# A change to a kernel

A Trainium2 kernel in raw Bass. Each change is traced through the code before it is run; then its result is given, and at the end why.

## The inputs

From the reference program:

~~~python
D_MODEL = 1024
BATCH = 1
SEQ = 512
DEPTH = 2
CHUNK = 64
D_MIX = D_MODEL
D_CONV = D_MIX // 2
D_POOL = D_MIX - D_CONV
CONV_HEADS = 8
CONV_WIDTH = 31
POOL_WINDOWS = (2, 4, 8, 16)
N_POOL_GROUPS = len(POOL_WINDOWS)
POOL_GROUP = D_POOL // N_POOL_GROUPS
D_IN = 2 * D_CONV + D_POOL
PEER_HEADS = 8
N_KEYS = 128
N_EXPERTS = N_KEYS * N_KEYS
D_KEY = 256
D_HALF = D_KEY // 2
PEER_TOPK = 16
PEER_BLOCK = 128
EPS = 1e-6
kernel_name = "hybrid_conv_pool_peer_encoder"
_drawn_inputs = setup_inputs
def setup_inputs(seed: int = 0) -> dict:
    key = jax.random.key(seed)
    ks = jax.random.split(key, 24)
    f32 = jnp.float32
    D = D_MODEL
    def nrm(k, shape, scale):
        return jax.random.normal(k, shape, f32) * scale
    return {
        "x": nrm(ks[0], (BATCH, SEQ, D), 1.0),
        "c": nrm(ks[1], (BATCH, D), 1.0),
        "w_ada": nrm(ks[2], (DEPTH, D, 6 * D), 0.5 * D ** -0.5),
        "b_ada": nrm(ks[3], (DEPTH, 6 * D), 0.02),
        "norm1_g": 1.0 + nrm(ks[4], (DEPTH, D), 0.05),
        "norm2_g": 1.0 + nrm(ks[5], (DEPTH, D), 0.05),
        "w_in": nrm(ks[6], (DEPTH, D, D_IN), D ** -0.5),
        "w_out": nrm(ks[7], (DEPTH, D_MIX, D), D_MIX ** -0.5),
        "conv_w": nrm(ks[8], (DEPTH, CONV_WIDTH, D_CONV), CONV_WIDTH ** -0.5),
        "conv_b": nrm(ks[9], (DEPTH, D_CONV), 0.02),
        "conv_ln_g": 1.0 + nrm(ks[10], (DEPTH, D_CONV), 0.05),
        "conv_ln_b": nrm(ks[11], (DEPTH, D_CONV), 0.02),
        "pool_w": nrm(ks[12], (DEPTH, N_POOL_GROUPS, POOL_GROUP, POOL_GROUP), POOL_GROUP ** -0.5),
        "pool_b": nrm(ks[13], (DEPTH, N_POOL_GROUPS, POOL_GROUP), 0.02),
        "pool_scale": 1.0 + nrm(ks[14], (DEPTH, D_POOL), 0.1),
        "peer_wq": nrm(ks[15], (DEPTH, D, PEER_HEADS * D_KEY), D ** -0.5),
        "peer_keys": nrm(ks[16], (DEPTH, PEER_HEADS, 2, N_KEYS, D_HALF), D_HALF ** -0.5),
        "peer_u": nrm(ks[17], (DEPTH, N_EXPERTS, D), D ** -0.5),
        "peer_v": nrm(ks[18], (DEPTH, N_EXPERTS, D), (PEER_HEADS * PEER_TOPK) ** -0.5),
        "final_g": 1.0 + nrm(ks[19], (D,), 0.05),
    }
def setup_inputs(seed=0):
    import zlib
    import numpy as np
    out = dict(_drawn_inputs(seed))
    spreads = {}
    factors = {'norm1_g': 3.355,
     'norm2_g': 8.0,
     'conv_b': 8.0,
     'conv_ln_g': 5.498,
     'conv_ln_b': 8.0,
     'pool_b': 8.0,
     'peer_wq': 2.858,
     'peer_keys': 2.828,
     'peer_u': 3.158,
     'peer_v': 2.842}
    for name, (base, spread) in spreads.items():
        noise = np.random.default_rng([zlib.crc32(name.encode()), seed]).standard_normal(out[name].shape)
        drawn = base * np.exp(spread * noise) if base else spread * noise
        out[name] = __import__('jax').numpy.asarray(drawn.astype(out[name].dtype))
    for name, factor in factors.items():
        out[name] = (out[name] * factor).astype(out[name].dtype)
    return out
~~~

## The kernel

This version passes the check below. Parts that the changes do not touch are left out, as marked.

~~~python
from contextlib import ExitStack
import concourse.bass as bass
from concourse import mybir
ALU = mybir.AluOpType
ACT = mybir.ActivationFunctionType
AX_X = mybir.AxisListType.X
F32 = mybir.dt.float32
F32R = mybir.dt.float32r
F16 = mybir.dt.float16
U32 = mybir.dt.uint32
I32 = mybir.dt.int32
P = 128
LOWEST = -3.4028234e38
GATE_UP = 16384.0
COL_NORM1, COL_NORM2, COL_BADA = 0, 8, 16
COL_CONVB, COL_LNG, COL_LNB, COL_POOLB, COL_POOLS, COL_CONVW = 64, 68, 72, 76, 80, 84
def hybrid_encoder(nc, x_in, c_in, ada_t, win_t, wout_t, wq_t, u_t, v_t, keys_in, poolw_in, small_in,
# ... lines 18 to 20 left out
    KC = D // P
    LAST = DEPTH - 1
    T = x_in.shape[2]
    N_WIN, N_WOUT, N_WQ, N_U, N_V = (w.shape[1] for w in (win_t, wout_t, wq_t, u_t, v_t))
    CONV = N_WIN // 3
    TAPS = 31
    WINDOWS = (2, 4, 8, 16)
    HEADS, TOPK = N_WQ // 2, 16
    SEGS = 2 * HEADS
    TT = T // P
    EPS = 1e-6
    RING = 4
    UPAD, ZPAD = TAPS - 1, max(WINDOWS)
    stages, base = {}, 0
    for name, n in (("win", N_WIN), ("wout", N_WOUT), ("wq", N_WQ), ("u", N_U), ("v", N_V)):
        assert n % RING == 0
        stages[name] = base
        base += n
    CHUNKS = base
# ... lines 40 to 54 stand in the diff
            return ctx.enter_context(nc.sbuf_tensor(name, shape, dt))
        def sem(name):
            return ctx.enter_context(nc.semaphore(name))
        x = sb("x", [P, KC, T])
        h = sb("h", [P, KC, T])
        h_hi = sb("h_hi", [P, KC, T], F32R)
        h_lo = sb("h_lo", [P, KC, T], F32R)
        ring = sb("ring", [P, RING, KC * P])
        w_hi = sb("w_hi", [P, 2, KC * P], F32R)
        w_lo = sb("w_lo", [P, 2, KC * P], F32R)
        v_hi = sb("v_hi", [P, 2, T], F32R)
        v_lo = sb("v_lo", [P, 2, T], F32R)
        norm_tmp = sb("norm_tmp", [P, 4, T])
        scratch = sb("scratch", [P, 32 * T])
        u_pad = sb("u_pad", [P, CONV, UPAD + T])
        z_pad = sb("z_pad", [P, CONV, ZPAD + T])
        keys = sb("keys", [P, SEGS * P])
# ... lines 72 to 78 stand in the diff
        finalg = sb("finalg", [P, KC])
        mod_sum = sb("mod_sum", [P, N_ADA])
        mod = sb("mod", [P, N_ADA])
        coef = sb("coef", [P, 2, KC])
        def part(at, n):
            return scratch[:, at * T:(at + n) * T]
# ... lines 85 to 87 left out
        pooled = part(20, 4).rearrange("p (c t) -> p c t", t=T)
        psum_a = part(24, 3)[:, 0:2 * (ZPAD + T)].rearrange("p (c t) -> p c t", t=ZPAD + T)
        conv_odd = part(27, 1)
        sig = part(28, 2).rearrange("p (c t) -> p c t", t=T)
        poolw = part(30, 1).rearrange("p (g d) -> p g d", d=P)
        iota_i = part(31, 1)[:, 0:P].bitcast(I32)
# ... lines 94 to 103 stand in the diff
        rest = hf[:, 3 * T:8 * T]
        vals = rest[:, 0:256].rearrange("p (s k) -> p s k", k=TOPK)
        idx_u = rest[:, 256:512].bitcast(U32).rearrange("p (s k) -> p s k", k=TOPK)
        idx_f = rest[:, 512:768].rearrange("p (s k) -> p s k", k=TOPK)
        best = rest[:, 768:896].rearrange("p (s k) -> p s k", k=TOPK)
        bj = rest[:, 896:1024].bitcast(U32)
        ja_u = rest[:, 1024:1152].bitcast(U32)
# ... lines 111 to 123 stand in the diff
        x_landed, const_landed, cond_landed = sem("x_landed"), sem("const_landed"), sem("cond_landed")
        small_landed, poolw_landed, keys_landed = sem("small_landed"), sem("poolw_landed"), sem("keys_landed")
        consts_made, cond_ready = sem("consts_made"), sem("cond_ready")
        x_new = sem("x_new")
        squared, summed, var_ready, root_ready = sem("squared"), sem("summed"), sem("var_ready"), sem("root_ready")
        scaled, h_ready = sem("scaled"), sem("h_ready")
        dve_step, act_step, pool_step = sem("dve_step"), sem("act_step"), sem("pool_step")
        coef_ready = sem("coef_ready")
        ada_landed = [sem(f"ada_landed{s}") for s in range(RING)]
        ada_used = [sem(f"ada_used{s}") for s in range(RING)]
        sig_ready, u_ready, z_ready = sem("sig_ready"), sem("u_ready"), sem("z_ready")
        pads_zeroed, pooled_ready, pool_product = sem("pads_zeroed"), sem("pooled_ready"), sem("pool_product")
        conv_ready, centered, ln_squared, normed = sem("conv_ready"), sem("centered"), sem("ln_squared"), sem("normed")
        ln_summed = sem("ln_summed")
        mix_a_ready, mix_b_ready = sem("mix_a_ready"), sem("mix_b_ready")
        hi_ready_h, lo_ready_h = sem("hi_ready_h"), sem("lo_ready_h")
# ... lines 140 to 149 stand in the diff
        out_ready, out_stored = sem("out_ready"), sem("out_stored")
        ROOTS = 3
        def wait_landed(eng, l, first, n):
            eng.wait_ge(tile_landed[n % RING], 16 * ROUNDS * l + 16 * first + 16 * (n // RING) + 16)
        def wait_hi(eng, l, first, n):
            eng.wait_ge(split_hi, CHUNKS * l + RING * first + (n + 1))
        def wait_lo(eng, l, first, n):
            eng.wait_ge(tile_used[n % RING], ROUNDS * l + first + (n // RING) + 2)
        def wait_product(eng, l, first, n):
            eng.wait_ge(chunk_done, CHUNKS * l + RING * first + (n + 3))
        def wait_ada(eng, sems, base, l, s, r):
            eng.wait_ge(sems[s], base * (N_ADA // RING) + base * ADA_ROUNDS * l + base * r + base)
        def settle(eng):
            eng.nop(nofuse=True)
        block = ctx.enter_context(nc.Block())
        @block.sync
        def _(sp):
            sp.dma_start(x[:, :, :], x_in).then_inc(x_landed, 16)
            sp.dma_start(cond[:, :], c_in.to_broadcast([P, D])).then_inc(cond_landed, 16)
            sp.dma_start(finalg[:, :], finalg_in).then_inc(const_landed, 16)
            sp.dma_start(ident[:, :], ident_in).then_inc(const_landed, 16)
            with sp.Fori(0, N_ADA // RING) as r:
                for s in range(RING):
                    sp.wait_ge(ada_used[s], r + 1)
                    sp.dma_start(ada[:, s, :], ada_t[0, RING * r + s]).then_inc(ada_landed[s], 16)
            def load_tile(l, src, i, first, n):
# ... lines 176 to 196 stand in the diff
                    load_tile(l, v_t, s, 0, stages["v"] + s)
                for s in range(RING):
                    sp.wait_ge(ga_stored[s], 16 * (N_U // RING) * l + 16 * (N_U // RING) + 16)
                settle(sp)
                def rounds(start, end, with_ada):
                    with sp.Fori(start, end) as r:
                        for s in range(ADA_STEP if with_ada else 0):
                            wait_ada(sp, ada_used, 1, l, s, r)
                            sp.dma_start(ada[:, s, :], ada_t[(l + 1) % DEPTH, ADA_STEP * r + s]).then_inc(ada_landed[s], 16)
# ... lines 206 to 214 left out
            for k in range(KC):
                sp.wait_ge(out_ready, k + 1)
                sp.dma_start(out[:, k, :], h[:, k, :]).then_inc(out_stored, 16)
            sp.wait_ge(out_stored, 16 * KC)
        @block.tensor
        def _(pe):
# ... lines 221 to 227 stand in the diff
                for k in range(KC):
                    pe.wait_ge(squared, KC * n_norm + (k + 1))
                    mm = pe.matmul(bank[:, 0, :], ones[:, :], sq[:, k, :], start=(k == 0), stop=(k == KC - 1))
                mm.then_inc(summed, 1)
            def product(l, first, n, to):
                b = n % 2
                wait_hi(pe, l, first, n)
# ... lines 235 to 238 left out
                wait_lo(pe, l, first, n)
                for k in range(KC):
                    mm = pe.matmul(to, w_lo[:, b, k * P:(k + 1) * P], h_hi[:, k, :], start=False, stop=(k == KC - 1))
                mm.then_inc(chunk_done, 1)
            with pe.Fori(0, DEPTH) as l:
# ... lines 244 to 254 left out
                for j in range(CONV):
                    pe.wait_ge(conv_ready, CONV * l + (j + 1))
                    mm = pe.matmul(bank[:, 0, :], ones[:, :], conv_y[:, j, :], start=(j == 0), stop=(j == CONV - 1))
                mm.then_inc(ln_summed, 1)
                pe.wait_ge(centered, CONV * l + CONV)
                for j in range(CONV):
                    pe.wait_ge(ln_squared, CONV * l + (j + 1))
                    mm = pe.matmul(bank[:, 0, :], ones[:, :], sq[:, j, :], start=(j == 0), stop=(j == CONV - 1))
                mm.then_inc(ln_summed, 1)
# ... lines 264 to 270 left out
                for n in range(N_WQ):
                    if n >= 6:
                        pe.wait_ge(q_ready, N_WQ * l + (n - 6 + 1))
                    product(l, 0, stages["wq"] + n, bank[:, 2 + n % 6, :])
                pe.wait_ge(q_ready, N_WQ * l + N_WQ)
                pe.wait_ge(keys_landed, 16 * l + 16)
                for a in range(TT):
                    if a >= 2:
                        pe.wait_ge(score_ready, 4 * TT * l + 4 * (a - 1))
                    for s in range(SEGS):
                        mm = pe.matmul(bank[:, 4 * (a % 2) + s // 4, (s % 4) * P:(s % 4 + 1) * P],
                                       q_t[:, s, a * P:(a + 1) * P], keys_v[:, s, :], start=True, stop=True)
                        if s % 4 == 3:
                            mm.then_inc(score_product, 1)
                def up_chunk(r, s):
                    pe.wait_ge(gelu_done, N_U * l + RING * r + s + 1)
# ... lines 287 to 314 stand in the diff
                    b = s % 2
                    wait_hi(pe, l, r, stages["v"] + s)
                    pe.wait_ge(w_ready, N_V * l + RING * r + (s + 1 + RING))
                    for k in list(range(2, KC)) + [0, 1]:
                        if first and k == 0:
                            pe.wait_ge(gelu_done, N_U * l + N_U + 2)
                        for part_w in (v_hi, v_lo):
                            pe.matmul(bank[:, k, :], w_hi[:, b, k * P:(k + 1) * P], part_w[:, b, :],
                                      start=(first and part_w is v_hi), stop=False)
                    wait_lo(pe, l, r, stages["v"] + s)
                    for k in range(KC):
# ... lines 326 to 332 stand in the diff
                    for s in range(RING):
                        down_chunk(r, s)
                for s in range(RING):
                    down_chunk(N_V // RING - 1, s, last=(s == RING - 1))
            sum_squares(2 * DEPTH)
        @block.scalar
        def _(act):
# ... lines 340 to 350 stand in the diff
                act.wait_ge(x_new, x_count)
                for k in range(KC):
                    act.activation(sq[:, k, :], x[:, k, :], ACT.Square).then_inc(squared, 1)
            def root(n_root):
                act.wait_ge(var_ready, n_root + 1)
                act.activation(norm_tmp[:, 1, :], norm_tmp[:, 0, :], ACT.Sqrt).then_inc(root_ready, 1)
            with act.Fori(0, DEPTH) as l:
                def hi(first, n):
                    wait_landed(act, l, first, n)
                    wait_product(act, l, first, n - 2)
                    copy(w_hi[:, n % 2, :], ring[:, n % RING, :]).then_inc(split_hi, 1)
# ... lines 362 to 376 left out
                for n in range(N_WIN):
                    wait_product(act, l, 0, n)
                    if n < 2 * CONV and n % 2 == 0:
# ... lines 380 to 382 left out
                        act.activation(sig[:, j % 2, :], bank[:, 2 + n % 6, :], ACT.Sigmoid).then_inc(sig_ready, 1)
                    if n >= 2 * CONV:
                        copy(z_pad[:, n - 2 * CONV, ZPAD:], bank[:, 2 + n % 6, :]).then_inc(z_ready, 1)
# ... lines 386 to 393 left out
                for j in range(CONV):
                    act.wait_ge(normed, CONV * l + (j + 1))
                    act.activation(mix[:, j, :], conv_y[:, j, :], ACT.Silu, bias=small[:, COL_LNB + j:COL_LNB + j + 1],
                                   scale=small[:, COL_LNG + j:COL_LNG + j + 1]).then_inc(mix_a_ready, 1)
# ... lines 398 to 405 left out
                for n in range(N_WQ):
                    hi(0, stages["wq"] + n + 2)
                    copy(q_t[:, n, :], bank[:, 2 + n % 6, :]).then_inc(q_ready, 1)
                for a in range(TT):
                    for b in range(4):
                        act.wait_ge(score_product, 4 * TT * l + (4 * a + b + 1))
                        copy(scores[:, a, 4 * b:4 * b + 4, :],
                             bank[:, 4 * (a % 2) + b, :].rearrange("p (s k) -> p s k", k=P)).then_inc(score_ready, 1)
                def gelu(r, s):
                    act.wait_ge(ga_stored[s], 16 * (N_U // RING) * l + 16 * r + 16)
                    act.activation(norm_tmp[:, s, :], bank[:, s % 2, :], ACT.Gelu).then_inc(gelu_done, 1)
# ... lines 417 to 452 stand in the diff
                with act.Fori(0, N_V // RING - 1) as r:
                    for s in range(RING):
                        hi(r, stages["v"] + s + 2)
                for s in range(RING - 2):
                    hi(N_V // RING - 1, stages["v"] + s + 2)
            squares(2 * DEPTH, 2 * KC * DEPTH + 1)
            root(ROOTS * DEPTH)
# ... lines 460 to 470 stand in the diff
                settle(pool)
                pool.memset(u_pad[:, :, 0:UPAD], 0.0)
                pool.memset(z_pad[:, :, 0:ZPAD], 0.0)
                pool.memset(psum_a[:, :, 0:ZPAD], 0.0).then_inc(pads_zeroed, 1)
                pool.wait_ge(pads_zeroed, l + 1)
                def lo(first, n):
                    wait_hi(pool, l, first, n)
                    pool.tensor_tensor(w_lo[:, n % 2, :], ring[:, n % RING, :], w_hi[:, n % 2, :].bitcast(F32),
                                       ALU.subtract).then_inc(tile_used[n % RING], 1)
                for n in range(N_WIN):
                    lo(0, n)
                def step(ins):
                    steps[0] += 1
                    ins.then_inc(pool_step, 1)
                    pool.wait_ge(pool_step, STEPS * l + steps[0])
                    settle(pool)
                for g, w in enumerate(WINDOWS):
                    pool.wait_ge(z_ready, CONV * l + (g + 1))
                    src, width = z_pad[:, g, :], 1
                    flip = 0
                    while width < w:
                        dst = psum_a[:, flip, :]
                        step(pool.tensor_tensor(dst[:, ZPAD:], src[:, ZPAD:], src[:, ZPAD - width:ZPAD + T - width], ALU.add))
                        src, width, flip = dst, 2 * width, 1 - flip
                    other = psum_a[:, flip, :]
                    step(pool.tensor_scalar(other[:, ZPAD:], src[:, ZPAD:], 1.0 / w, 0.0, ALU.mult, ALU.add))
                    step(pool.tensor_tensor(other[:, ZPAD:ZPAD + w], src[:, ZPAD:ZPAD + w], inv_count[:, 0:w], ALU.mult))
                    pool.tensor_tensor(pooled[:, g, :], other[:, ZPAD:], z_pad[:, g, ZPAD:], ALU.subtract)\
# ... lines 499 to 512 stand in the diff
            dve.wait_ge(dve_step, 1)
            dve.reciprocal(inv_count[:, :], inv_count[:, :]).then_inc(dve_step, 1)
            dve.wait_ge(dve_step, 2)
            dve.wait_ge(x_landed, 16)
            dve.nop().then_inc(x_new, 1)
            FIRST = 2
            for s in range(RING):
                dve.nop().then_inc(ada_used[s], 1)
            def modulate(s, m):
                dve.scalar_tensor_tensor(ada[:, s, :], ada[:, s, :], 1.0, cond[:, :], ALU.mult, ALU.mult,
                                         accum_out=mod_sum[:, bass.ds(m, 1)]).then_inc(ada_used[s], 1)
# ... lines 524 to 528 left out
            def count(ins):
                steps[0] += 1
                ins.then_inc(dve_step, 1)
            def rstd(l, n_root, to_var):
# ... lines 533 to 535 left out
                def link(ins):
                    count(ins)
                    dve.wait_ge(dve_step, STEPS * l + (FIRST + steps[0]))
# ... lines 539 to 550 left out
            with dve.Fori(0, DEPTH) as l:
                def link(ins):
                    count(ins)
                    dve.wait_ge(dve_step, STEPS * l + (FIRST + steps[0]))
                def lo_h(n_norm, n, col):
                    for k in range(KC):
# ... lines 557 to 562 stand in the diff
                    dve.wait_ge(ada_used[s], rounds_before + (N_ADA // RING + 1))
                link(dve.tensor_tensor(mod[:, :], mod_sum[:, :], small[:, COL_BADA:COL_BADA + N_ADA], ALU.add))
                for which, (col, gain) in enumerate(((KC, COL_NORM1), (4 * KC, COL_NORM2))):
                    dve.scalar_tensor_tensor(coef[:, which, :], mod[:, col:col + KC], 1.0, small[:, gain:gain + KC],
                                             ALU.add, ALU.mult).then_inc(coef_ready, 1)
                dve.wait_ge(coef_ready, 2 * l + 2)
# ... lines 569 to 571 left out
                for j in range(CONV):
# ... lines 573 to 577 left out
                    for k in range(TAPS):
                        w = small[:, COL_CONVW + j * TAPS + k:COL_CONVW + j * TAPS + k + 1]
                        acc = conv_y[:, j, :] if k % 2 == 0 else conv_odd
                        src = u_pad[:, j, k:k + T]
                        if k >= 2:
                            dve.wait_ge(dve_step, STEPS * l + (FIRST + steps[0] - 1))
# ... lines 584 to 589 left out
                    dve.wait_ge(dve_step, STEPS * l + (FIRST + steps[0]))
                    dve.tensor_tensor(conv_y[:, j, :], conv_y[:, j, :], conv_odd, ALU.add).then_inc(conv_ready, 1)
                    dve.wait_ge(conv_ready, CONV * l + (j + 1))
                for g in range(CONV):
                    dve.wait_ge(pool_product, CONV * l + (g + 1))
                    dve.tensor_scalar(mix[:, CONV + g, :], bank[:, 4 + g, :], small[:, COL_POOLB + g:COL_POOLB + g + 1],
                                      small[:, COL_POOLS + g:COL_POOLS + g + 1], ALU.add, ALU.mult).then_inc(mix_b_ready, 1)
                dve.wait_ge(ln_summed, 2 * l + 1)
                for j in range(CONV):
                    dve.scalar_tensor_tensor(conv_y[:, j, :], bank[:, 0, :], -1.0 / (CONV * P), conv_y[:, j, :],
                                             ALU.mult, ALU.add).then_inc(centered, 1)
# ... lines 601 to 603 left out
                for j in range(CONV):
                    dve.tensor_tensor(conv_y[:, j, :], conv_y[:, j, :], r, ALU.mult).then_inc(normed, 1)
# ... lines 606 to 608 left out
                       .then_inc(lo_ready_h, 1)
                for n in range(N_WOUT):
                    wait_product(dve, l, 0, stages["wout"] + n)
                    dve.scalar_tensor_tensor(x[:, n, :], bank[:, 2 + n % 6, :], mod[:, 2 * KC + n:2 * KC + n + 1],
                                             x[:, n, :], ALU.mult, ALU.add).then_inc(x_new, 1)
                norm(l, 2 * l + 1, ROOTS * l + 2, coef[:, 1, :], scaled)
# ... lines 615 to 623 stand in the diff
                    every(n, lambda s: dve.max(v_of(s)[:, 0:8], values(s)))
                    every(n, lambda s: dve.max_index(i_of(s)[:, 0:8], v_of(s)[:, 0:8], values(s)))
                    every(n, lambda s: dve.match_replace(spare(s), v_of(s)[:, 0:8], values(s), LOWEST))
                    every(n, lambda s: dve.max(v_of(s)[:, 8:16], spare(s)))
                    every(n, lambda s: dve.max_index(i_of(s)[:, 8:16], v_of(s)[:, 8:16], spare(s)))
                big_s = big.rearrange("p (s k) -> p s k", k=P)
# ... lines 630 to 639 stand in the diff
                    sc_a = scores[:, a, :, :]
# ... lines 641 to 646 stand in the diff
                    top16(HEADS, lambda s: big_c[:, s, :], lambda s: sc_c[:, s, :], lambda s: best[:, s, :],
                          lambda s: bj_v[:, s, :])
                    count(dve.tensor_scalar(ja_u, bj, 4, None, ALU.logical_shift_right))
                    link(dve.tensor_scalar(jb_u, bj, TOPK - 1, None, ALU.bitwise_and))
                    count(dve.tensor_copy(idx_f[:, :, :], idx_u[:, :, :]))
                    count(dve.tensor_copy(ja_f.rearrange("p s k -> p (s k)"), ja_u))
                    link(dve.tensor_copy(jb_f.rearrange("p s k -> p (s k)"), jb_u))
# ... lines 654 to 690 stand in the diff
                    dve.wait_ge(g_landed[s], 16 * (N_V // RING) * l + 16 * r + 16)
                    dve.tensor_tensor(ga_in[:, s, :], ga_in[:, s, :], g_in[:, s, :], ALU.mult).then_inc(w_step, 1)
                    dve.wait_ge(w_step, 2 * N_V * l + 2 * RING * r + (2 * s + 1))
                    wait_product(dve, l, r, stages["v"] + s - 2)
                    dve.tensor_copy(v_hi[:, b, :], ga_in[:, s, :]).then_inc(w_step, 1)
                    dve.wait_ge(w_step, 2 * N_V * l + 2 * RING * r + (2 * s + 2))
                    dve.tensor_tensor(v_lo[:, b, :], ga_in[:, s, :], v_hi[:, b, :].bitcast(F32), ALU.subtract)\
                       .then_inc(w_ready, 1)
# ... lines 699 to 711 left out
                for k in range(KC):
                    dve.scalar_tensor_tensor(x[:, k, :], bank[:, k, :], mod[:, 5 * KC + k:5 * KC + k + 1],
                                             x[:, k, :], ALU.mult, ALU.add).then_inc(x_new, 1)
# ... lines 715 to 717 left out
def kernel(**inputs):
# ... lines 719 to 723 left out
    KC = D // P
# ... lines 725 to 731 left out
    order = [b for j in range(conv) for b in (conv + j, j)] + list(range(2 * conv, 3 * conv))
# ... lines 733 to 738 left out
        "win_t": tiles(a["w_in"])[:, order],
        "wout_t": tiles(a["w_out"]),
        "wq_t": tiles(a["peer_wq"]),
# ... lines 742 to 762 left out
~~~

## The check

Each version is built for the chip and then run in the instruction-level simulator with its race detector on. The run must end, and the outputs must be finite and agree with the reference within bounds. A version can fail by a data race, a semaphore race, a deadlock, NaN or inf, wrong values, a read of memory that it has not written, or a refusal by the build. The simulator fills memory that was never written with NaN and refuses most reads of bytes that still belong to an earlier tile.

## Change 1, to the kernel above

~~~diff
--- before.py
+++ after.py
@@ -40,15 +40,16 @@
     ROUNDS = CHUNKS // RING
     ADA_STEP = 2
     ADA_ROUNDS = N_ADA // ADA_STEP
-    RETRIEVING = 9 * N_U // 32
-    EARLY, LATE = RETRIEVING + 2 * RING, N_U // 2
-    TOK = T // LATE
-    GTOK = 64
-    GBLOCKS = T // GTOK
-    GCH = GTOK // TOK
-    PER_BANK = 512 // P
+    PICKS = HEADS * TOPK
+    IN_FLIGHT = 32
+    PACE = 3900
+    RETRIEVED = (11, 28, 46, 63)
+    RETRIEVING = -(-RETRIEVED[-1] // RING) * RING
+    ZERO_CHUNKS = 4
+    ZERO_PIECES = N_U // ZERO_CHUNKS
     ga_dram = nc.dram_tensor("ga_scratch", [N_U, P, T], F32, kind="Internal").ap()
-    g_dram = nc.dram_tensor("g_scratch", [GBLOCKS, P, N_U, GTOK], F32, kind="Internal").ap()
+    g_dram = nc.dram_tensor("g_scratch", [N_U, P, T], F32, kind="Internal").ap()
+    g_flat = g_dram.rearrange("c p t -> (c p t)").unsqueeze(1)
     ctx = ExitStack()
     with ctx:
         def sb(name, shape, dt=F32):
@@ -72,7 +73,7 @@
         small = sb("small", [P, COL_CONVW + CONV * TAPS])
         ones = sb("ones", [P, P])
         ident = sb("ident", [P, P])
-        iota_b = sb("iota_b", [P, P], F16)
+        token = sb("token", [P, TT])
         iota_f = sb("iota_f", [P, 16])
         inv_count = sb("inv_count", [P, 16])
         cond = sb("cond", [P, D])
@@ -94,10 +95,10 @@
         ada = part(16, 8).rearrange("p (s c) -> p s c", c=D)
         q_t = part(0, 16).rearrange("p (n t) -> p n t", t=T)
         scores = part(16, 16).rearrange("p (a s k) -> p a s k", a=TT, s=SEGS)
-        g_out = part(0, 32).rearrange("p (b i t) -> p b i t", b=2, t=GTOK)
         ga_in = part(0, RING).rearrange("p (s t) -> p s t", t=T)
         g_in = part(RING, RING).rearrange("p (s t) -> p s t", t=T)
-        i1_t, i2_t, ghi_t, glo_t = (keys[:, n * T:(n + 1) * T] for n in range(4))
+        put_at = keys[:, 0:TT * PICKS].bitcast(U32)
+        put = keys[:, TT * PICKS:2 * TT * PICKS]
         keys_v = keys[:, :].rearrange("p (s k) -> p s k", k=P)
         hf = h[:, :, :].rearrange("p c t -> p (c t)")
         i1_f, i2_f, gate = (hf[:, n * T:(n + 1) * T].rearrange("p (a m) -> p a m", a=TT) for n in range(3))
@@ -111,13 +112,13 @@
         jb_u = rest[:, 1152:1280].bitcast(U32)
         ja_f = rest[:, 1280:1408].rearrange("p (s k) -> p s k", k=TOPK)
         jb_f = rest[:, 1408:1536].rearrange("p (s k) -> p s k", k=TOPK)
-        gsum = rest[:, 1536:1536 + TT * HEADS]
-        ginv = rest[:, 1600:1600 + TT * HEADS]
+        gsum = rest[:, 1536:1536 + HEADS]
+        ginv = rest[:, 1600:1600 + HEADS]
         big = u_pad[:, :, :].rearrange("p c t -> p (c t)")[:, 0:SEGS * P]
         big2 = z_pad[:, :, :].rearrange("p c t -> p (c t)")[:, 0:SEGS * P]
-        hb = hf.bitcast(F16)
-        hot2 = hb[:, 0:2 * TOK * P].rearrange("p (b j i) -> p b j i", b=2, j=TOK)
-        hot1 = hb[:, 2 * TOK * P:6 * TOK * P].rearrange("p (b j q i) -> p b j q i", b=2, j=TOK, q=2)
+        expert = rest[:, 1664:1664 + PICKS]
+        spot = rest[:, 1792:1792 + PICKS]
+        zeros = v_lo[:, 0, :].bitcast(F32)
         bank = ctx.enter_context(nc.psum_tensor("bank", [P, 8, 512], F32))
         tile_landed = [sem(f"tile_landed{s}") for s in range(RING)]
         tile_used = [sem(f"tile_used{s}") for s in range(RING)]
@@ -140,10 +141,9 @@
         q_ready, score_product, score_ready = sem("q_ready"), sem("score_product"), sem("score_ready")
         split_hi, chunk_done, gelu_done = sem("split_hi"), sem("chunk_done"), sem("gelu_done")
         ga_stored = [sem(f"ga_stored{s}") for s in range(RING)]
-        retrieved, exp_done, gate_ready = sem("retrieved"), sem("exp_done"), sem("gate_ready")
-        turned = sem("turned")
-        hot_ready, gate_product, gate_copied = sem("hot_ready"), sem("gate_product"), sem("gate_copied")
-        g_stored = [sem(f"g_stored{b}") for b in range(2)]
+        retrieved, exp_done = sem("retrieved"), sem("exp_done")
+        zeros_made, g_zeroed, put_ready = sem("zeros_made"), sem("g_zeroed"), sem("put_ready")
+        put_landed = [sem(f"put_landed{a}") for a in range(TT)]
         ga_landed = [sem(f"ga_landed{s}") for s in range(RING)]
         g_landed = [sem(f"g_landed{s}") for s in range(RING)]
         w_step, w_ready = sem("w_step"), sem("w_ready")
@@ -176,21 +176,38 @@
                 sp.wait_ge(tile_used[n % RING], ROUNDS * l + first + (n // RING + 1))
                 sp.dma_start(ring[:, n % RING, :], src[l, i]).then_inc(tile_landed[n % RING], 16)
             with sp.Fori(0, DEPTH) as l:
-                for stage, src in (("win", win_t), ("wout", wout_t), ("wq", wq_t), ("u", u_t)):
-                    with sp.Fori(0, src.shape[1] // RING) as r:
-                        for s in range(RING):
-                            load_tile(l, src, RING * r + s, r, stages[stage] + s)
+                def zero(i):
+                    sp.dma_start(g_dram[ZERO_CHUNKS * i:ZERO_CHUNKS * i + ZERO_CHUNKS].rearrange("c p t -> p c t"),
+                                 zeros.unsqueeze(1).to_broadcast([P, ZERO_CHUNKS, T])).then_inc(g_zeroed, 16)
+                for n in range(N_WIN):
+                    load_tile(l, win_t, n, 0, stages["win"] + n)
+                for n in range(RING):
+                    load_tile(l, wout_t, n, 0, stages["wout"] + n)
+                sp.wait_ge(zeros_made, l + 1)
+                sp.wait_ge(w_ready, N_V * l + RING)
+                settle(sp)
+                for i in range(ZERO_PIECES - N_WOUT):
+                    zero(i)
+                for n in range(RING, N_WOUT):
+                    load_tile(l, wout_t, n, 0, stages["wout"] + n)
+                for n in range(N_WQ):
+                    load_tile(l, wq_t, n, 0, stages["wq"] + n)
+                    if n % 2:
+                        zero(ZERO_PIECES - N_WOUT + n // 2)
+                with sp.Fori(0, N_U // RING) as r:
+                    for s in range(RING):
+                        load_tile(l, u_t, RING * r + s, r, stages["u"] + s)
                 def load_back(first, n):
                     c, slot = RING * first + n, n % RING
                     sp.wait_ge(w_ready, N_V * l + RING * first + (n + 1))
                     sp.dma_start(ga_in[:, slot, :], ga_dram[c]).then_inc(ga_landed[slot], 16)
-                    sp.dma_start(g_in[:, slot, :].rearrange("p (b t) -> p b t", t=GTOK),
-                                 g_dram[:, :, c, :].rearrange("b p t -> p b t")).then_inc(g_landed[slot], 16)
+                    sp.dma_start(g_in[:, slot, :], g_dram[c]).then_inc(g_landed[slot], 16)
                 load_tile(l, v_t, 0, 0, stages["v"])
-                for b in range(2):
-                    sp.wait_ge(g_stored[b], 16 * (GBLOCKS // 2) * l + 16 * (GBLOCKS // 2) + 16)
+                for a in range(TT):
+                    sp.wait_ge(put_landed[a], 16 * PICKS * l + 16 * PICKS)
                 for s in range(RING):
                     sp.wait_ge(ga_stored[s], 16 * (N_U // RING) * l + 16 * (N_U // RING - 2) + 16)
+                settle(sp)
                 for n in range(RING - 1):
                     load_back(0, n)
                 for s in range(1, RING):
@@ -221,7 +238,6 @@
             for s in range(RING):
                 pe.nop().then_inc(tile_used[s], 1)
             pe.nop().then_inc(chunk_done, 2)
-            pe.nop().then_inc(gate_product, 2)
             pe.wait_ge(const_landed, 32)
             pe.wait_ge(consts_made, 2)
             def sum_squares(n_norm):
@@ -287,28 +303,7 @@
                     product(l, r, stages["u"] + s, bank[:, s % 2, :])
                 pe.wait_ge(score_ready, 4 * TT * l + 4 * TT)
                 settle(pe)
-                with pe.Fori(0, RETRIEVING // RING + 1) as r:
-                    for s in range(RING):
-                        up_chunk(r, s)
-                pe.wait_ge(gate_ready, l + 1)
-                for n, src in enumerate((i1_f, i2_f, gate)):
-                    for a in range(TT):
-                        mm = pe.transpose(bank[:, 2 + n, a * P:(a + 1) * P], src[:, a, :], ident[:, :])
-                mm.then_inc(turned, 1)
-                for s in range(RING):
-                    up_chunk(RETRIEVING // RING + 1, s)
-                with pe.Fori(0, LATE // RING) as r:
-                    for s in range(RING):
-                        up_chunk(r + EARLY // RING, s)
-                        b = s % 2
-                        pe.wait_ge(hot_ready, LATE * l + RING * r + s + 1)
-                        pe.wait_ge(gate_copied, LATE * l + RING * r + s + 1)
-                        for j in range(TOK):
-                            to = bank[:, 2 + 2 * b + j // PER_BANK, (j % PER_BANK) * P:(j % PER_BANK + 1) * P]
-                            for q in range(2):
-                                mm = pe.matmul(to, hot2[:, b, j, :], hot1[:, b, j, q, :], start=(q == 0), stop=(q == 1))
-                        mm.then_inc(gate_product, 1)
-                with pe.Fori((EARLY + LATE) // RING, N_U // RING) as r:
+                with pe.Fori(0, N_U // RING) as r:
                     for s in range(RING):
                         up_chunk(r, s)
                 def down_chunk(r, s, first=False, last=False):
@@ -326,7 +321,6 @@
                         mm = pe.matmul(bank[:, k, :], w_lo[:, b, k * P:(k + 1) * P], v_hi[:, b, :],
                                        start=False, stop=last)
                     mm.then_inc(chunk_done, 1)
-                pe.wait_ge(gate_copied, LATE * l + LATE + 2)
                 for s in range(RING):
                     down_chunk(0, s, first=(s == 0))
                 with pe.Fori(1, N_V // RING - 1) as r:
@@ -340,11 +334,8 @@
             def copy(to, of):
                 return act.activation(to, of, ACT.Copy)
             act.nop().then_inc(gelu_done, 2)
-            act.nop().then_inc(gate_copied, 2)
             for s in range(RING):
                 act.nop().then_inc(ga_stored[s], 16)
-            for b in range(2):
-                act.nop().then_inc(g_stored[b], 16)
             act.wait_ge(cond_landed, 16)
             act.activation(cond[:, :], cond[:, :], ACT.Silu).then_inc(cond_ready, 1)
             def squares(n_norm, x_count):
@@ -417,36 +408,17 @@
                     act.wait_ge(gelu_done, N_U * l + RING * r + (s + 3))
                     act.dma_start(ga_dram[RING * r + s], norm_tmp[:, s, :]).then_inc(ga_stored[s], 16)
                 act.preload_act_table(ACT.Gelu)
-                with act.Fori(0, RETRIEVING // RING) as r:
-                    for s in range(RING):
-                        hi(r, stages["u"] + s + 2)
-                        gelu(r, s)
-                act.wait_ge(retrieved, TT * l + TT)
-                act.activation(gate[:, :, :], gate[:, :, :], ACT.Exp).then_inc(exp_done, 1)
-                act.preload_act_table(ACT.Gelu)
-                for r in range(RETRIEVING // RING, EARLY // RING):
-                    for s in range(RING):
-                        hi(r, stages["u"] + s + 2)
-                        gelu(r, s)
-                with act.Fori(0, GBLOCKS // 2) as pair:
-                    for b in range(2):
-                        for n in range(GCH):
-                            r = 2 * GCH // RING * pair + (EARLY + GCH * b + n) // RING
-                            s = (GCH * b + n) % RING
-                            hi(r, stages["u"] + s + 2)
-                            gelu(r, s)
-                            act.wait_ge(gate_product, LATE * l + 2 * GCH * pair + (GCH * b + n + 3))
-                            if n == 0:
-                                act.wait_ge(g_stored[b], 16 * (GBLOCKS // 2) * l + 16 * pair + 16)
-                            for half in range(TOK // PER_BANK):
-                                t0 = n * TOK + half * PER_BANK
-                                ins = act.activation(g_out[:, b, :, t0:t0 + PER_BANK],
-                                                     bank[:, 2 + 2 * (s % 2) + half, :].rearrange("p (t i) -> p i t", i=P),
-                                                     ACT.Copy, scale=1.0 / GATE_UP)
-                            ins.then_inc(gate_copied, 1)
-                        act.wait_ge(gate_copied, LATE * l + 2 * GCH * pair + (GCH * b + GCH + 2))
-                        act.dma_start(g_dram[2 * pair + b], g_out[:, b, :, :]).then_inc(g_stored[b], 16)
-                with act.Fori((EARLY + LATE) // RING, N_U // RING) as r:
+                tile = 0
+                for n in range(RETRIEVING):
+                    hi(n // RING, stages["u"] + n % RING + 2)
+                    gelu(n // RING, n % RING)
+                    while tile < TT and RETRIEVED[tile] == n + 1:
+                        act.wait_ge(retrieved, TT * l + tile + 1)
+                        act.activation(gate[:, tile, :], gate[:, tile, :], ACT.Exp).then_inc(exp_done, 1)
+                        act.preload_act_table(ACT.Gelu)
+                        tile += 1
+                assert tile == TT
+                with act.Fori(RETRIEVING // RING, N_U // RING) as r:
                     for s in range(RING):
                         hi(r, stages["u"] + s + 2)
                         gelu(r, s)
@@ -460,11 +432,12 @@
         @block.gpsimd
         def _(pool):
             pool.memset(ones[:, :], 1.0).then_inc(consts_made, 1)
-            pool.iota(iota_i, [[1, P]], base=0, channel_multiplier=0).then_inc(pool_step, 1)
-            pool.wait_ge(pool_step, 1)
+            pool.iota(iota_i[:, 0:16], [[1, 16]], base=0, channel_multiplier=0).then_inc(pool_step, 1)
+            pool.iota(iota_i[:, 16:16 + TT], [[P, TT]], base=0, channel_multiplier=1).then_inc(pool_step, 1)
+            pool.wait_ge(pool_step, 2)
             pool.tensor_copy(iota_f[:, :], iota_i[:, 0:16]).then_inc(pool_step, 1)
-            pool.tensor_copy(iota_b[:, :], iota_i).then_inc(consts_made, 1)
-            steps = [2]
+            pool.tensor_copy(token[:, :], iota_i[:, 16:16 + TT]).then_inc(consts_made, 1)
+            steps = [3]
             STEPS = 18
             with pool.Fori(0, DEPTH) as l:
                 pool.wait_ge(x_new, 2 * KC * l + 1)
@@ -499,14 +472,28 @@
                         .then_inc(pooled_ready, 1)
                     pool.wait_ge(pooled_ready, CONV * l + (g + 1))
                 settle(pool)
-                assert steps[0] == STEPS + 2, steps
-                with pool.Fori(N_WIN // RING, ROUNDS) as r:
+                assert steps[0] == STEPS + 3, steps
+                with pool.Fori(N_WIN // RING, stages["u"] // RING) as r:
+                    for s in range(RING):
+                        lo(r, s)
+                pool.wait_ge(g_zeroed, 16 * ZERO_PIECES * l + 16 * ZERO_PIECES)
+                for a in range(TT):
+                    pool.wait_ge(put_ready, TT * l + (a + 1))
+                    settle(pool)
+                    for m in range(PICKS):
+                        if m >= IN_FLIGHT and m % TOPK == 0:
+                            pool.wait_ge(put_landed[a], 16 * PICKS * l + 16 * (m - IN_FLIGHT + 1))
+                            settle(pool)
+                        n = a * PICKS + m
+                        pool.indirect_dma_start(g_flat, bass.IndirectOffsetOnAxis(ap=put_at[:, n:n + 1], axis=0),
+                                                put[:, n:n + 1], None).then_inc(put_landed[a], 16)
+                with pool.Fori(stages["v"] // RING, ROUNDS) as r:
                     for s in range(RING):
                         lo(r, s)
         @block.vector
         def _(dve):
             steps = [0]
-            STEPS = 3 * 5 + 1 + CONV * TAPS + TT * (5 * (SEGS + HEADS) + 12) + 7
+            STEPS = 3 * 5 + 1 + CONV * TAPS + TT * (5 * (SEGS + HEADS) + 12) + TT * (PICKS + 5)
             dve.nop().then_inc(w_ready, RING)
             dve.wait_ge(consts_made, 2)
             dve.tensor_scalar(inv_count[:, :], iota_f[:, :], 1.0, None, ALU.add).then_inc(dve_step, 1)
@@ -557,6 +544,9 @@
                         dve.wait_ge(hi_ready_h, 3 * KC * l + (n + k + 1))
                         dve.scalar_tensor_tensor(h_lo[:, k, :], h[:, k, :], mod[:, col + k:col + k + 1],
                                                  h_hi[:, k, :].bitcast(F32), ALU.add, ALU.subtract).then_inc(lo_ready_h, 1)
+                dve.tensor_scalar(v_lo[:, 0, :].rearrange("p (n k) -> p n k", k=P),
+                                  ones[:, :].unsqueeze(1).to_broadcast([P, T // P, P]), 0.0, None, ALU.mult)\
+                   .then_inc(zeros_made, 1)
                 dve.wait_ge(small_landed, 16 * l + 16)
                 for s in range(RING):
                     rounds_before = ADA_ROUNDS * l if s < ADA_STEP else 0 * l
@@ -615,9 +605,22 @@
                 lo_h(2 * l + 1, 2 * KC, 3 * KC)
                 dve.wait_ge(q_ready, N_WQ * l + N_WQ)
                 dve.wait_ge(lo_ready_h, 3 * KC * l + 3 * KC)
+                chunks = [0]
+                read = [PACE // 2]
+                def lo(first, n):
+                    wait_hi(dve, l, first, n)
+                    dve.tensor_tensor(w_lo[:, n % 2, :], ring[:, n % RING, :], w_hi[:, n % 2, :].bitcast(F32),
+                                      ALU.subtract).then_inc(tile_used[n % RING], 1)
+                def pace(n):
+                    read[0] += n + 64
+                    if read[0] >= PACE:
+                        lo(chunks[0] // RING, stages["u"] + chunks[0] % RING)
+                        chunks[0] += 1
+                        read[0] -= PACE
                 def every(n, make):
                     for s in range(n):
                         count(make(s))
+                        pace(SEGS * P // n)
                     dve.wait_ge(dve_step, STEPS * l + (FIRST + steps[0]))
                     settle(dve)
                 def top16(n, values, spare, v_of, i_of):
@@ -630,10 +633,28 @@
                 big_c = big.rearrange("p (s k) -> p s k", k=TOPK * TOPK)
                 big_4 = big.rearrange("p (s i j) -> p s i j", i=TOPK, j=TOPK)
                 eq_4 = big2.rearrange("p (s i j) -> p s i j", i=TOPK, j=TOPK)
+                same = big2.rearrange("p (s k) -> p s k", k=PICKS)
                 shape4 = [P, HEADS, TOPK, TOPK]
                 v2 = vals.rearrange("p (h e) k -> p h e k", e=2)
                 i2 = idx_f.rearrange("p (h e) k -> p h e k", e=2)
                 bj_v = bj.rearrange("p (s k) -> p s k", k=TOPK)
+                def finish(a):
+                    dve.wait_ge(exp_done, TT * l + a + 1)
+                    gate_a = gate[:, a, :].rearrange("p (h k) -> p h k", k=TOPK)
+                    link(dve.tensor_reduce(gsum, gate_a, AX_X, ALU.add))
+                    link(dve.reciprocal(ginv, gsum))
+                    link(dve.tensor_tensor(gate_a, gate_a, ginv.unsqueeze(2).to_broadcast([P, HEADS, TOPK]), ALU.mult))
+                    link(dve.scalar_tensor_tensor(expert, i1_f[:, a, :], float(P), i2_f[:, a, :], ALU.mult, ALU.add))
+                    for m in range(PICKS):
+                        n = a * PICKS + m
+                        if m >= TOPK and m % HEADS == 0:
+                            dve.wait_ge(dve_step, STEPS * l + (FIRST + steps[0] - HEADS))
+                            settle(dve)
+                        count(dve.scalar_tensor_tensor(same[:, m % TOPK, :], expert, expert[:, m:m + 1], gate[:, a, :],
+                                                       ALU.is_equal, ALU.mult, accum_out=put[:, n:n + 1]))
+                        pace(PICKS)
+                    link(dve.tensor_scalar(spot, expert, float(T), token[:, a:a + 1], ALU.mult, ALU.add))
+                    dve.tensor_copy(put_at[:, a * PICKS:(a + 1) * PICKS], spot).then_inc(put_ready, 1)
                 for a in range(TT):
                     dve.wait_ge(score_ready, 4 * TT * l + 4 * (a + 1))
                     settle(dve)
@@ -641,6 +662,11 @@
                     sc_c = sc_a.rearrange("p s k -> p (s k)").rearrange("p (s k) -> p s k", k=TOPK * TOPK)
                     top16(SEGS, lambda s: sc_a[:, s, :], lambda s: big_s[:, s, :], lambda s: vals[:, s, :],
                           lambda s: idx_u[:, s, :])
+                    if a == 1:
+                        dve.wait_ge(score_ready, 4 * TT * l + 4 * TT)
+                    if a >= 1:
+                        finish(a - 1)
+                    pace(SEGS * P)
                     link(dve.tensor_tensor(big_4, v2[:, :, 0, :].unsqueeze(3).to_broadcast(shape4),
                                            v2[:, :, 1, :].unsqueeze(2).to_broadcast(shape4), ALU.add))
                     settle(dve)
@@ -654,37 +680,22 @@
                     for half, (jf, to) in enumerate(((ja_f, i1_f), (jb_f, i2_f))):
                         link(dve.tensor_tensor(eq_4, jf.unsqueeze(3).to_broadcast(shape4),
                                                iota_f[:, :].unsqueeze(1).unsqueeze(1).to_broadcast(shape4), ALU.is_equal))
+                        pace(SEGS * P)
                         link(dve.tensor_tensor(eq_4, eq_4, i2[:, :, half, :].unsqueeze(2).to_broadcast(shape4), ALU.mult))
+                        pace(SEGS * P)
                         link(dve.tensor_reduce(to[:, a, :].rearrange("p (h k) -> p h k", k=TOPK), eq_4, AX_X, ALU.add))
+                        pace(SEGS * P)
                     dve.tensor_tensor(gate[:, a, :].rearrange("p (h k) -> p h k", k=TOPK), best[:, :, :],
                                       best[:, :, 0:1].to_broadcast([P, HEADS, TOPK]), ALU.subtract).then_inc(retrieved, 1)
                     dve.wait_ge(retrieved, TT * l + (a + 1))
-                dve.wait_ge(exp_done, l + 1)
-                gate_v = gate.rearrange("p a (h k) -> p (a h) k", k=TOPK)
-                link(dve.tensor_reduce(gsum, gate_v, AX_X, ALU.add))
-                link(dve.reciprocal(ginv, gsum))
-                dve.tensor_tensor(gate_v, gate_v, ginv.unsqueeze(2).to_broadcast([P, TT * HEADS, TOPK]), ALU.mult)\
-                   .then_inc(gate_ready, 1)
-                dve.wait_ge(turned, l + 1)
-                count(dve.tensor_copy(i1_t, bank[:, 2, :]))
-                count(dve.tensor_copy(i2_t, bank[:, 3, :]))
-                gb = hf[:, 3 * T:4 * T].bitcast(F16)[:, 0:T]
-                link(dve.tensor_scalar(gb, bank[:, 4, :], GATE_UP, None, ALU.mult))
-                link(dve.tensor_copy(ghi_t, gb))
-                link(dve.scalar_tensor_tensor(glo_t, bank[:, 4, :], GATE_UP, ghi_t, ALU.mult, ALU.subtract))
-                settle(dve)
-                with dve.Fori(0, LATE // RING) as r:
+                    assert chunks[0] == RETRIEVED[a], (a, chunks[0])
+                finish(TT - 1)
+                while chunks[0] % RING:
+                    lo(chunks[0] // RING, stages["u"] + chunks[0] % RING)
+                    chunks[0] += 1
+                with dve.Fori(chunks[0] // RING, N_U // RING) as r:
                     for s in range(RING):
-                        b = s % 2
-                        dve.wait_ge(gate_product, LATE * l + RING * r + (s + 1))
-                        for j in range(TOK):
-                            t = RING * TOK * r + (s * TOK + j)
-                            col = bass.ds(t, 1)
-                            dve.tensor_scalar(hot2[:, b, j, :], iota_b[:, :], i2_t[:, col], None, ALU.is_equal)
-                            for q, g_part in enumerate((ghi_t, glo_t)):
-                                ins = dve.tensor_scalar(hot1[:, b, j, q, :], iota_b[:, :], i1_t[:, col], g_part[:, col],
-                                                        ALU.is_equal, ALU.mult)
-                        ins.then_inc(hot_ready, 1)
+                        lo(r, stages["u"] + s)
                 def weights(r, s):
                     b = s % 2
                     dve.wait_ge(ga_landed[s], 16 * (N_V // RING) * l + 16 * r + 16)
~~~

### Trace

1. The diff, hunk by hunk.
- Constants: PICKS, IN_FLIGHT, PACE, RETRIEVED, ZERO_*; `g_dram` becomes [N_U, P, T], with flat view `g_flat`.
- Tiles: `iota_b` gives way to `token`; `put_at`/`put` lie in `keys`; `expert`/`spot` lie in `rest`; `zeros` is `v_lo[:, 0, :]`.
- Semaphores: `zeros_made`, `g_zeroed`, `put_ready`, `put_landed[4]` arrive; the hot/gate/turned ones go.
- SP: zeroing DMAs between weight loads; waits on `put_landed`; plain `g_in` loads.
- PE: transposes and one-hot matmuls (banks 2 to 5) go.
- ACT: per-tile Exp; the PSUM evacuation goes.
- Pool: two iotas; `lo` only for win..wq and v; 512 indirect DMAs.
- DVE: makes zeros, does `lo` for u, `pace`, `finish(a)`; the hot loops go.

2. Build-time counts. N_WQ=16, HEADS=8, SEGS=16, TT=4, PICKS=128. `every(16)` adds 16·192=3072 and `every(8)` adds 8·320=2560, five each: 15360+12800. Seven `pace(2048)` calls add 7·2112=14784. A tile adds 42944. From 1950: 44894/3900 gives 11. Each later tile also has `finish`, 128·192=24576: totals 112414, 179934, 247454 give 28, 46, 63. The assert agrees with RETRIEVED. Each call adds less than 3900, so one subtraction suffices. DVE steps per `finish` are 4+128+1=133=PICKS+5; the removed seven match the dropped `+ 7`. Pool steps start at 3 and end at 21=STEPS+3.

3. Do the deliberately interleaved waits deadlock? Tile 0: ACT runs n=0..10, then waits `retrieved` 1. DVE has done `lo` for chunks 0..10 by then. `hi` of u0 and u1 comes from the wq loop, and `hi(n+2)` waits for its load and for product n, so gelu(10) is reachable and ACT has split through u12. After `retrieved`, ACT runs Exp and then n=11; DVE can do `lo` 11 and 12 at once, and later ones follow Exp. The middle trips (28 and 46) and last (63) have the same shape. At n=63 gelu needs `lo(63)`, which `finish(3)` or its remainder loop supplies after `exp_done` 4. The Fori then takes every remaining chunk. No cycle appears.

4. Is `tile_used` incremented by Pool and DVE unordered? u0 in a slot is loaded only after SP sees Pool's increment for that slot; ACT's `hi` waits for the load, and DVE's `lo` waits for `split_hi`. The return to Pool at v0 goes through the same chain. `w_lo[n%2]` is free because `hi` has waited for product n-2.

5. Zeroing. DVE writes `v_lo[:, 0, :]`, with `zeros_made`; SP waits l+1, and also `w_ready` ≥ N_V·l+4. `w_ready` begins at 4, so that means every `weights` of earlier layers is finished and its `g_in` load landed. Pieces: 32−8=24 first, then 24+n//2 for odd n=1..15, giving 24..31. Chunks 0..127 are all covered. Pool waits for all 32·16 before a put, a full total. The next writer of `v_lo` follows `g_landed`, which follows `put_landed`. For layer 1 the preceding DVE work reads the final banks; the exact wait is in lines left out.

6. Does `put` overwrite `keys` while PE still reads them? At a=1 DVE waits `score_ready` 4·TT before `finish(0)`, so every score product is complete. Columns 0..511 and 512..1023 fit in 2048. `same` lies in `big2`; slot m%16 is rewritten at m≥16 only after a wait for all but eight steps. For m=16 this covers 0..7, for m=120, 104..111. Earlier `eq_4` readers were linked.

7. Are values right? `spot` = expert·512 + token, maximum 16383·512+511=8388607, below 2^24, so fp32 is exact. `token` is 128a+p. The flat layout gives chunk i1, partition i2, token t, the same [i2, i1] meaning as the old matmul output. `put` sums the gates of every equal expert, so a repeated expert carries the full sum in each of its entries. All accumulators finish before the index copy, because the `link` of `spot` waits on every step; `put_ready` follows the index copy. Each DMA writes one address per partition, and distinct tokens never collide.

8. Consumer side. SP waits for every `put_landed[a]` at 16·128·l+16·128, a full count, before loading `g_in`. The regions of `ga_in`/`g_in` were `q_t`, whose readers ended before `score_ready`. The removed `gate_copied` wait guarded banks 2 to 5; now those banks are last read by score copies, which PE has waited for, and banks 0 and 1 keep the `gelu_done` wait. Exp on a tile follows its `retrieved`, and DVE reads it after `exp_done`.

9. New operands: GpSimd touches only SBUF and DRAM; the indirect DMA is on its queue; indices are U32 [P,1]; `accum_out` is [P,1]. `iota_f` is copied before `token` on the same Pool queue, and both have the same partition ownership. `consts_made` still reaches 2.

10. Puts in flight. At m=32 Pool waits for 16 on `put_landed[a]` with 32 DMAs outstanding; any of their engine increments could fill that count. The Trainium skill's DMA page warns that an intermediate value does not tell which transfer landed. Does anything rely on it? The wait only limits how many are outstanding: `put` and `put_at` columns are not reused there, and SP uses the full total. Still, it is the shape of a semaphore-race report.

11. Cross-head duplicates make two puts of one tile write the same word, up to 32 or more apart in flight, and the same page says DMAs of one queue are unordered. Both carry the same fp32 sum over the same 128 terms in the same order, so the bytes agree whichever lands last. A detector that compares addresses across the queue could still object. Values cannot go wrong.

12. Weighing: counts, deadlock, values and lifetimes close. The riskiest new access is the scatter into `g_flat`; its readers are closed by the full `put_landed` waits and its zeroing by `g_zeroed`. The remaining exposure is a report over equal-valued duplicate puts, or over the throttle wait. The forecast leans narrowly to a pass.

Verdict before the run: it passes the check (chance of passing: 57 in 100).

### Result

The version failed with a data race.

~~~text
RaceCondition: Single-core race (core 0)
WRITE(g_scratch) without proper synchronization with prior op WRITE(g_scratch) that updates put_landed0 to 128, but this WRITE only waited on put_landed0 >= 0. Both are SDMA packets (numbered per (queue, engine) ring, over the whole run, in the order their producers registered them): prior is packet #7 on SWDGE queue 0 (qPoolDynamic) engine 8; current is packet #16 on SWDGE queue 0 (qPoolDynamic) engine 8: same ring (engine 8), but no packet from #7 up to (not including) #16 carries DMB or WB, and a bit on the later packet itself orders nothing before it. Remedy: DMB or WB on the earlier packe [cut]
Prior Instruction I-4354 :  PL DMACopy out=[dt.float32@g_scratch_set:[[1, 8388608], [1, 1]]] in=[dt.float32@keys_set+519:[[2048, 128], [1, 1]], dt.uint32@keys_set+7:[[2048, 128], [1, 1]], R[Pool_last_index_4352]] queue=qPoolDynamic mode=Copy oob_is_err=True cce_op=AluOpType.bypass single_packet=False ant_dge_precooked=False  update:S[put_landed0]+=16
Current Instruction I-4381 :  PL DMACopy out=[dt.float32@g_scratch_set:[[1, 8388608], [1, 1]]] in=[dt.float32@keys_set+528:[[2048, 128], [1, 1]], dt.uint32@keys_set+16:[[2048, 128], [1, 1]], R[Pool_last_index_4379]] queue=qPoolDynamic mode=Copy oob_is_err=True cce_op=AluOpType.bypass single_packet=False ant_dge_precooked=False  update:S[put_landed0]+=16
~~~

## Trying a fix

Step 11 found this fault. `keys_set+7` with `keys_set+519`, and `keys_set+16` with `keys_set+528`, are picks 7 and 16 of tile 0, writing one `g_scratch` word unordered on engine 8. Repeats need distinct words. Step 10's `put_landed` throttle also counts partial totals and is mended.

~~~diff
--- before.py
+++ after.py
@@ -49,5 +49,5 @@
     ZERO_PIECES = N_U // ZERO_CHUNKS
     ga_dram = nc.dram_tensor("ga_scratch", [N_U, P, T], F32, kind="Internal").ap()
-    g_dram = nc.dram_tensor("g_scratch", [N_U, P, T], F32, kind="Internal").ap()
+    g_dram = nc.dram_tensor("g_scratch", [N_U + 1, P, T], F32, kind="Internal").ap()
     g_flat = g_dram.rearrange("c p t -> (c p t)").unsqueeze(1)
     ctx = ExitStack()
@@ -119,4 +119,6 @@
         expert = rest[:, 1664:1664 + PICKS]
         spot = rest[:, 1792:1792 + PICKS]
+        seen = rest[:, 1920:1920 + PICKS]
+        aside = rest[:, 2048:2048 + PICKS]
         zeros = v_lo[:, 0, :].bitcast(F32)
         bank = ctx.enter_context(nc.psum_tensor("bank", [P, 8, 512], F32))
@@ -482,6 +484,6 @@
                     settle(pool)
                     for m in range(PICKS):
-                        if m >= IN_FLIGHT and m % TOPK == 0:
-                            pool.wait_ge(put_landed[a], 16 * PICKS * l + 16 * (m - IN_FLIGHT + 1))
+                        if m > 0 and m % IN_FLIGHT == 0:
+                            pool.wait_ge(put_landed[a], 16 * PICKS * l + 16 * m)
                             settle(pool)
                         n = a * PICKS + m
@@ -494,5 +496,5 @@
         def _(dve):
             steps = [0]
-            STEPS = 3 * 5 + 1 + CONV * TAPS + TT * (5 * (SEGS + HEADS) + 12) + TT * (PICKS + 5)
+            STEPS = 3 * 5 + 1 + CONV * TAPS + TT * (5 * (SEGS + HEADS) + 12) + TT * (2 * PICKS + 9)
             dve.nop().then_inc(w_ready, RING)
             dve.wait_ge(consts_made, 2)
@@ -653,6 +655,16 @@
                         count(dve.scalar_tensor_tensor(same[:, m % TOPK, :], expert, expert[:, m:m + 1], gate[:, a, :],
                                                        ALU.is_equal, ALU.mult, accum_out=put[:, n:n + 1]))
+                        count(dve.scalar_tensor_tensor(big_s[:, m % TOPK, 0:m + 1], expert[:, 0:m + 1], expert[:, m:m + 1],
+                                                       ones[:, 0:m + 1], ALU.is_equal, ALU.mult,
+                                                       accum_out=seen[:, m:m + 1]))
                         pace(PICKS)
-                    link(dve.tensor_scalar(spot, expert, float(T), token[:, a:a + 1], ALU.mult, ALU.add))
+                    link(dve.scalar_tensor_tensor(aside.rearrange("p (h k) -> p h k", k=TOPK),
+                                                  iota_f[:, 0:HEADS].unsqueeze(2).to_broadcast([P, HEADS, TOPK]), float(TOPK),
+                                                  iota_f[:, :].unsqueeze(1).to_broadcast([P, HEADS, TOPK]),
+                                                  ALU.mult, ALU.add))
+                    link(dve.scalar_tensor_tensor(spot, expert, float(N_U * P), aside, ALU.subtract, ALU.subtract))
+                    link(dve.scalar_tensor_tensor(spot, seen, 1.0, spot, ALU.is_equal, ALU.mult))
+                    link(dve.scalar_tensor_tensor(spot, aside, float(N_U * P), spot, ALU.add, ALU.add))
+                    link(dve.tensor_scalar(spot, spot, float(T), token[:, a:a + 1], ALU.mult, ALU.add))
                     dve.tensor_copy(put_at[:, a * PICKS:(a + 1) * PICKS], spot).then_inc(put_ready, 1)
                 for a in range(TT):
~~~

Only the first pick of an expert keeps its word; a repeat goes to row 16384 + m of the added chunk, unique per pick and token. The largest index stays below 2^24. A `finish` now takes 2·PICKS+9 steps, `pace` is unchanged, and `seen` and `aside` fit in `rest`. Pool drains every 32 puts on a full count. The remaining risk is a fault in the scatter or the zeroing that this race hid. Chance of passing: 72 in 100.

The patched version passed the check.

Repeated experts now go to distinct words, which cures the overlap. No wait stands between picks 7 and 16 in the patched version either, so it is the new addresses that remove the reported race (the patched version was not run on a chip). The throttle hunk was not tested alone. "Pool drains every 32 puts" holds only inside a tile: none of these waits stands at a tile's start, so up to 64 puts can be outstanding there. Each tile takes 128 more compares and four more steps for the index, and its repeats are written to a chunk that nothing reads.

## Why change 1 failed

Puts of one ring are not ordered write after write, and across engines nothing is, as the Trainium skill's page "DMA: Bandwidth & Descriptors" states; two puts need a full-count wait or an explicit Pool drain between them, or different addresses. Before the change the one-hot matmuls summed repeated experts in PSUM, and each block of `g_dram` was stored once per layer. For the reported pair only the checker objects: both sums are equal, so either order leaves the same word (not run on a chip).

The trace in hindsight. Step 11 found the place and the lack of order, then let it go: "Both carry the same fp32 sum ... so the bytes agree whichever lands last." It added that a detector "could still object", but discounted this because the data are equal, while the stated check fails on any data race, whatever the values. Working out m = 16 in `if m >= IN_FLIGHT and m % TOPK == 0:` would have shown no wait at all between head 0 and head 1. Step 12 ranked this as an exposure and still forecast a pass.

Step 10's intermediate count is real: at m = 32 the wait is for 16 with 32 puts issued, and the increments it did not count are ordered neither after the wait nor after those it counted. No run reported it. In the patched version each such wait asks for everything issued on that semaphore. The pace totals of step 2 (44894, 112414, 179934, 247454) recount correctly.

To carry over. When a change scatters with several indirect DMAs, find which of them can name the same address, and check for a full-count semaphore wait between those or for distinct addresses. Equal values make the result safe but leave the write-write race that this check refuses.
